# A change to a kernel

A Trainium2 kernel in raw Bass. Each change is traced through the code before it is run; then its result is given, and at the end why.

## The inputs

From the reference program:

~~~python
D_MODEL = 2048
BATCH = 1
SEQ = 256
DEPTH = 1
CHUNK = 64
N_META = 16
Q_BLOCK = 128
N_BRANCH = 2
BRANCH_WIDTH = D_MODEL // 2
HD_A = 128
H_A = BRANCH_WIDTH // HD_A
KV_A = H_A // 2
ROT_A = HD_A // 4
H_IDX = D_MODEL // 128
D_IDX = 64
ROT_IDX = D_IDX // 4
TOPK_MAX = 256
DK_B = 128
H_B = BRANCH_WIDTH // DK_B
DV_B = BRANCH_WIDTH // H_B
ROPE_THETA = 500000.0
EPS = 1e-6
SPLIT_SIZES = (H_A * HD_A, KV_A * HD_A, KV_A * HD_A, BRANCH_WIDTH,
               H_IDX * D_IDX, D_IDX, H_IDX,
               H_B * DK_B, H_B * DK_B, H_B * DV_B, BRANCH_WIDTH,
               N_BRANCH * D_MODEL)
N_IN = sum(SPLIT_SIZES)
GRID_W = 64
CTX_LEN = 256
D_MIX = D_MODEL
HEAD_DIM = 128
NA_WIDTH = D_MIX // 2
NA_HEADS = NA_WIDTH // HEAD_DIM
NA_KH = 8
NA_KW = 16
FN_WIDTH = D_MIX // 4
FN_GROUPS = 4
FN_GROUP_DIM = FN_WIDTH // FN_GROUPS
HY_WIDTH = D_MIX - NA_WIDTH - FN_WIDTH
HY_ORDER = 2
HY_BANDS = 16
HY_EMB = 1 + 2 * HY_BANDS
HY_FILTER_HIDDEN = 64
HY_FAST_DECAY = 0.3
def setup_inputs(seed=0):
    out = dict(first_inputs(seed))
    for name, value in second_inputs(seed + 1).items():
        if name != "x":
            out[name + "_2"] = value
    return out
def setup_inputs(seed=0):
    import zlib
    import numpy as np
    out = dict(_drawn_inputs(seed))
    spreads = {}
    factors = {'hgrn_lb_logits': 8.0,
     'norm_g': 4.465,
     'q_norm_g': 8.0,
     'k_norm_g': 8.0,
     'idx_k_norm_g': 8.0,
     'hgrn_out_norm_g': 21.387,
     'norm1_g_2': 39.354,
     'norm2_g_2': 38.294,
     'na_rpb_2': 200.0,
     'hy_conv_b_2': 200.0,
     'hy_b1_2': 8.0,
     'hy_b2_2': 8.0,
     'hy_freq_2': 8.0,
     'hy_bias_2': 37.088,
     'mix_norm_g_2': 200.0,
     'ffn_conv_b_2': 54.655,
     'final_norm_g_2': 20.584}
    for name, (base, spread) in spreads.items():
        noise = np.random.default_rng([zlib.crc32(name.encode()), seed]).standard_normal(out[name].shape)
        drawn = base * np.exp(spread * noise) if base else spread * noise
        out[name] = jnp.asarray(drawn.astype(out[name].dtype))
    for name, factor in factors.items():
        out[name] = (out[name] * factor).astype(out[name].dtype)
    return out
~~~

## The kernel

This version passes the check below. Parts that the changes do not touch are left out, as marked.

~~~python
import concourse.bass as bass
from concourse import mybir
from contextlib import ExitStack
import numpy as np
D = 2048
KT = D // 128
SEQ = 256
META = 16
T = META + SEQ
TOPK = 64
EPS = 1e-6
NEG = -1e30
GONE = -3e38
UC = 256
UW = KT * UC
HW = UW // 2
C_QA, C_KA, C_VA, C_ZA, C_QI, C_KI = 0, 1024, 1536, 2048, 3072, 4096
C_WI, C_QB, C_FB, C_IB, C_ZB, C_G = 4160, 4176, 5200, 6224, 7248, 8272
V_ADAB, V_NG, V_N1 = 0, 96, 112
V_N2, V_C, V_CC, V_HCW, V_HCB, V_MIX = 128, 144, 160, 176, 212, 224
# ... lines 21 to 28 left out
U0, KIND, NUNITS = {}, {}, 0
UKIND = []
for _n, _k, _c in PHASES:
    U0[_n] = NUNITS
    KIND[_n] = _k
    NUNITS += _c
# ... lines 35 to 41 stand in the diff
def evacuated(u, p):
    return (u - p) // 2 + 1 if u >= p else 0
def program(nc, A, out):
# ... lines 45 to 49 left out
    with ctx:
# ... lines 51 to 53 left out
        def S(name):
            if name not in sems:
                sems[name] = ctx.enter_context(nc.semaphore(name))
            return sems[name]
        raw = [sb(f"raw{i}", [128, UW]) for i in range(2)]
# ... lines 59 to 62 left out
        ada = sb("ada", [128, 8192])
        arena = sb("arena", [128, 21300])
        ident = sb("ident", [128, 128])
        mean1 = sb("mean1", [128, 128])
        cols = sb("cols", [128, V_END])
# ... lines 68 to 70 left out
        small = sb("small", [128, 128])
        modL = sb("modL", [128, 96])
        modC = sb("modC", [128, 32])
        gains = sb("gains", [128, 48])
        silc = sb("silc", [128, 32])
        ps = [ctx.enter_context(nc.psum_tensor(f"ps{i}", [128, 512], F32)) for i in range(8)]
# ... lines 77 to 80 left out
        def RA(a, *shape):
            n = int(np.prod(shape))
            v = ada[:, a:a + n]
            return v.rearrange("p (a b) -> p a b", a=shape[0]) if len(shape) == 2 else v
# ... lines 85 to 90 left out
        projC = R(9408, 3, 1536)
        oT = R(14016, 16 * 256)
# ... lines 93 to 95 left out
        perm = R(18960, 2, 128)
# ... lines 97 to 105 stand in the diff
        vc = R(14336, 2, 1024)
        xs1 = R(4096, 2, D)
        fhT = R(4096, 16 * 256)
        qkT = R(4096, 16 * 256)
        v2 = R(8192, 2, 1024)
# ... lines 111 to 113 left out
        y2a = R(16384, 2, 1024)
# ... lines 115 to 134 left out
        L2, P2, PT2 = RA(3072, 2, 512), RA(4096, 2, 512), RA(5120, 2, 512)
# ... lines 136 to 142 left out
        w_in = A["w_in"].rearrange("l (kt p) n -> p (l kt) n", p=128)
        w_br = A["w_branch"].rearrange("l b (kt p) n -> p (l b kt) n", p=128)
        w_o = A["w_out"].rearrange("l (kt p) n -> p (l kt) n", p=128)
# ... lines 146 to 152 left out
        w_ada = A["ada_w_2"].rearrange("l (kt p) n -> p (l kt) n", p=128)
        w_in2 = A["w_in_2"].rearrange("l (kt p) n -> p (l kt) n", p=128)
# ... lines 155 to 165 left out
        def units(eng, n, body):
            if n >= 4:
                with eng.Fori(0, n // 2) as j:
                    for i in range(2):
                        body(j * 2, i)
                if n % 2:
                    body(n - 1, 0)
            else:
                for i in range(n):
                    body(0, i)
        def stream(eng, split, name, evac, last=False):
            u0, n = U0[name], NU[name]
            def step(base, i):
                split(u0, base, i + 1, KIND[name])
                evac(base, i)
            m = n - 1
            if m >= 4:
                with eng.Fori(0, m // 2) as j:
                    for i in range(2):
                        step(j * 2, i)
                if m % 2:
                    step(m - 1, 0)
            else:
                for k in range(m):
                    step(0, k)
            if not last:
                split(u0 + n, 0, 0, UKIND[u0 + n])
            evac(n - 1 - (n - 1) % 2, (n - 1) % 2)
# ... lines 194 to 213 left out
        def _(sp):
# ... lines 215 to 232 left out
            def load(src, kind, u0, base, i, c):
                p = (u0 + i) % 2
                if u0 + i >= 2:
                    sp.wait_ge(S("split_lo"), base * 2 + 2 * (u0 + i) - 2)
                dst = raw[p][:, :].rearrange("p (kt n) -> p kt n", n=UC)
                sp.dma_start(dst, src[:, :, bass.ds(c, UC)]).then_inc(S(f"loaded{p}"), 16)
# ... lines 239 to 247 left out
            sp.wait_ge(S("split_lo"), 2 * u - 2)
            kv = raw[u % 2][:, :].rearrange("p (kt n) -> p kt n", n=UC)
            for d, c, n in ((0, C_KI, 64), (64, C_KI, 64), (128, C_WI, 16)):
                sp.dma_start(kv[:, :, d:d + n], w_in[:, :, c:c + n]).then_inc(S(f"loaded{u % 2}"), 16)
            for u, n, c0 in ((U0["B"], 2, C_KA), (U0["B"] + 2, 4, C_FB), (U0["C"], 2, C_VA), (U0["C"] + 2, 4, C_IB)):
                units(sp, n, lambda b, i: load(w_in, "Tx", u, b, i, b * UC + (c0 + UC * i)))
# ... lines 254 to 294 stand in the diff
            for dst, src in ((kF, A["k_F"]), (kG, A["k_G"]), (w3[0:64, :], A["hy_w3_2"].rearrange("a k n -> (a k) n")),
# ... lines 296 to 301 left out
                sp.dma_start(dst, src).then_inc(S("fh_in"), 16)
# ... lines 303 to 309 left out
            for rq in range(2):
                for h in range(8):
                    src = bass.AP(rpb.tensor, h * 465 + (5 - rq) * 31 + 15 - 63, [[1, 64], [31, 6], [1, 64]])
# ... lines 313 to 324 left out
            def down(name, c):
                def one(b, i):
                    p = (U0[name] + i) % 2
                    sp.wait_ge(S("split_lo"), b * 2 + 2 * (U0[name] + i) - 2)
                    sp.dma_start(rx(raw[p][:, :], 4), w_dn[:, bass.ds(b * 4 + 4 * i, 4), 1024 * c:1024 * c + 1024])\
                        .then_inc(S(f"loaded{p}"), 16)
# ... lines 331 to 336 left out
            sp.wait_ge(S("out"), 32)
# ... lines 338 to 350 stand in the diff
            def own(name):
                own_n[name] = own_n.get(name, 0) + 1
                act.wait_ge(S(name), own_n[name])
# ... lines 354 to 413 left out
                def f(base, i):
                    p = (U0[name] + i) % 2
                    for h in range(2):
                        act.wait_ge(S("mm_half"), base * 2 + (2 * (U0[name] + i) + h + 1))
                        c = nc.scalar.activation(dst[:, bass.ds(base * (2 * n) + (dst0 + (2 * i + h) * n), n)],
                                                 ps[2 * p + h][:, 0:n], ACT.Copy)
                    c.then_inc(S(f"gemm_free{p}"), 1)
# ... lines 421 to 469 left out
            P = RA(3072 + 544, 2, T)
            L = RA(3072, 2, T)
            PT = RA(4224, 2, 384)
            for a in range(16):
                act.wait_ge(S("at_max"), a + 1)
                if a >= 2:
                    act.wait_ge(S("at_tp"), a - 1)
                nc.scalar.activation(P[:, a % 2, :], L[:, a % 2, :], ACT.Exp, bias=small[:, 8 + a % 2:9 + a % 2],
                                     accum_out=small[:, 10 + a % 2:11 + a % 2]).then_inc(S("at_exp"), 1)
                own("at_exp")
                for b in ([a - 1] if a >= 1 else []) + ([a] if a == 15 else []):
# ... lines 481 to 488 stand in the diff
            own("hg_q")
# ... lines 490 to 493 left out
            nc.scalar.activation(small[:, 16:32], small[:, 16:32], ACT.Exp).then_inc(S("lb_exp"), 1)
# ... lines 495 to 498 left out
            E = R(0, 2048)
# ... lines 500 to 536 left out
            copy_planes(1, R(4096, 4096), lambda q: (wait_evacs(act, U0["E"] + 7), act.wait_ge(S("mm_half"), 2 * U0["F"])))
            nothing = lambda base, i: None
            stream(act, hi, "F", nothing)
            def ev_N(dst, name, dst0=0):
                def f(base, i):
                    p = (U0[name] + i) % 2
                    act.wait_ge(S("mm_half"), base * 2 + (2 * (U0[name] + i) + 2))
                    for t in range(2):
                        c = nc.scalar.activation(dst[:, t, bass.ds(base * UC + (dst0 + UC * i), UC)], ps[2 * p + t][:, 0:UC], ACT.Copy)
                    c.then_inc(S(f"gemm_free{p}"), 1)
                return f
# ... lines 548 to 554 stand in the diff
            wait_evacs(act, U0["F"] + 7)
            for t in range(2):
                rms(5 + t, x1[:, t, :], 128, D, scr2)
            planes(2, lambda kt: gains[:, kt:kt + 1], lambda kt: modL[:, kt:kt + 1], 256)
            stream(act, hi, "I1", ev_T(fhT, "I1", 256))
            wait_evacs(act, U0["I1"] + 7)
# ... lines 561 to 586 left out
            stream(act, hi, "I2", ev_T(qkT, "I2", 256))
            stream(act, hi, "J", ev_N(v2, "J"))
            def pt2(b):
# ... lines 590 to 596 stand in the diff
                if a >= 2:
                    act.wait_ge(S("na_tp"), a - 1)
                    act.wait_ge(S("na_inv"), a - 1)
                nc.scalar.activation(P2[:, a % 2, :], L2[:, a % 2, :], ACT.Exp, bias=small[:, 8 + a % 2:9 + a % 2],
                                     accum_out=small[:, 10 + a % 2:11 + a % 2]).then_inc(S("na_exp"), 1)
# ... lines 602 to 605 left out
            act.wait_ge(S("na_out"), 16)
# ... lines 607 to 641 left out
        def _(dve):
            own_n = {}
            def own(name):
                own_n[name] = own_n.get(name, 0) + 1
                dve.wait_ge(S(name), own_n[name])
            n_chain = [0]
            def chain(ins):
                n_chain[0] += 1
# ... lines 650 to 656 stand in the diff
                p = (u0 + i) % 2
                if kind == "DN":
                    dve.wait_ge(S("dn_hi"), base + (u0 + i - U0["M0"] + 1))
                    v.tensor_tensor(plo[:, 4 * p:4 * p + 4, 0:256], rx(actT[:, bass.ds(base * 1024 + 1024 * i, 1024)], 4),
                                    phi[:, 4 * p:4 * p + 4, 0:256].bitcast(F32), ALU.subtract).then_inc(S("dn_lo"), 1)
                for h in range(2):
                    dve.wait_ge(S("split_hi"), base * 2 + (2 * (u0 + i) + h + 1))
                    v.tensor_tensor(sview(kind, wlo[h], h), wview(kind, raw[p], h),
                                    sview(kind, whi[h], h).bitcast(F32), ALU.subtract).then_inc(S("split_lo"), 1)
# ... lines 666 to 676 left out
            def copy_planes(s, src):
                for q in range(4):
                    dve.wait_ge(S("cp_hi"), 4 * s + q + 1)
                    v.tensor_tensor(plo[:, 4 * q:4 * q + 4, 0:256], rx(src[:, 1024 * q:1024 * q + 1024], 4),
                                    phi[:, 4 * q:4 * q + 4, 0:256].bitcast(F32), ALU.subtract).then_inc(S("cp_lo"), 1)
# ... lines 682 to 686 left out
            none = lambda base, i: None
# ... lines 688 to 693 stand in the diff
            rt = RA(2048, 2, 512)
# ... lines 695 to 720 left out
            for qt in range(2):
                for h in range(16):
# ... lines 723 to 726 left out
                    v.scalar_tensor_tensor(sc, rl[:, s % 2, :], wi[:, qt, h:h + 1], adm[:, qt, :] if h == 0 else sc,
                                           ALU.mult, ALU.add).then_inc(S("ix_acc"), 1)
                    own("ix_acc")
                dve.wait_ge(S("ix_acc"), 16 * qt + 16)
                for _r in range(TOPK // 8):
                    chain(v.max(m8, sc))
# ... lines 733 to 738 stand in the diff
            dve.wait_ge(S("sel"), 2)
# ... lines 740 to 746 stand in the diff
                if a >= 2:
                    dve.wait_ge(S("at_exp"), a - 1)
                chain(v.scalar_tensor_tensor(L[:, a % 2, :], ps[4 + a % 2][:, 0:T], scale, selb[:, a // 8, :], ALU.mult, ALU.add))
                v.reduce_max(small[:, 8 + a % 2:9 + a % 2], L[:, a % 2, :], AX, negate=True).then_inc(S("at_max"), 1)
                own("at_max")
            def norm_p(a):
                dve.wait_ge(S("at_exp"), a + 1)
                chain(v.reciprocal(small[:, 12:13], small[:, 10 + a % 2:11 + a % 2]))
                v.tensor_scalar(P[:, a % 2, :], P[:, a % 2, :], small[:, 12:13], None, ALU.mult).then_inc(S("at_norm"), 1)
                own("at_norm")
            for a in range(16):
# ... lines 758 to 768 stand in the diff
            v.tensor_tensor(small[:, 24:32], l1, small[:, 40:48], ALU.subtract).then_inc(S("lb_diff"), 1)
# ... lines 770 to 782 left out
            G = R(0, 8, T)
            rst = R(3200, T)
            bx = RA(6144, 2048)
# ... lines 786 to 795 left out
            Qt, Kt, attn = RA(0, 2048), RA(2048, 2048), RA(4096, 2048)
            E = R(0, 2048)
            lvl = R(2176, 8, 128).bitcast(I32)
            chain(v.memset(attn, 0.0))
# ... lines 800 to 832 stand in the diff
            v.tensor_tensor(KD[:, :, 0:META], bm3, bm3[:, :, META - 1:META].to_broadcast([128, 8, META]), ALU.subtract)
            v.tensor_tensor(KD[:, :, META:144], bx3[:, :, 0:128], bx3[:, :, 127:128].to_broadcast([128, 8, 128]), ALU.subtract)\
# ... lines 835 to 840 left out
            v.tensor_tensor(Qt, q, E, ALU.mult).then_inc(S("q_in"), 1)
# ... lines 842 to 845 left out
            for h in range(8):
                dve.wait_ge(S("kd_mm"), h + 1)
                chain(v.tensor_copy(S1[:, h, :], ps[6 + h % 2][:, 0:128]))
                v.scalar_tensor_tensor(S2[:, h, :], S1[:, h, :], rx(E, 8)[:, h, 127:128], ps[6 + h % 2][:, 128:256],
                                       ALU.mult, ALU.add).then_inc(S("state"), 1)
                own("state")
            for g in range(4):
                dve.wait_ge(S("hg_root"), g + 1)
                w = slice(2048 + 512 * g, 2560 + 512 * g)
                chain(v.reciprocal(RA(4096 + 512 * g, 512), RA(2048 + 512 * g, 512)))
# ... lines 856 to 902 stand in the diff
                w = slice(1024 * c, 1024 * c + 1024)
                v.tensor_tensor(oT[:, w], oT[:, w], gz[:, w], ALU.mult).then_inc(S("y_done"), 1)
# ... lines 905 to 907 left out
            def merge(base, i):
                p = (U0["E"] + i) % 2
                for h in range(2):
                    dve.wait_ge(S("mm_half"), base * 2 + (2 * (U0["E"] + i) + h + 1))
                    ga = gz[:, bass.ds(base * 512 + (4096 + 256 * (2 * i + h)), 256)]
                    gb = gz[:, bass.ds(base * 512 + (8192 + 256 * (2 * i + h)), 256)]
                    v.tensor_tensor(ga, ga, ps[2 * p + h][:, 0:256], ALU.mult)
                    v.tensor_tensor(gb, gb, ps[2 * p + h][:, 256:512], ALU.mult).then_inc(S("gated"), 1)
# ... lines 916 to 924 stand in the diff
            def resid(base, i):
                p = (U0["F"] + i) % 2
                dve.wait_ge(S("mm_half"), base * 2 + (2 * (U0["F"] + i) + 2))
                for t in range(2):
# ... lines 929 to 945 stand in the diff
            stream(dve, lo, "I1", none)
# ... lines 947 to 1032 left out
            def na_logits(a):
                qt, h = a // 8, a % 8
# ... lines 1035 to 1038 left out
                chain(v.scalar_tensor_tensor(rx(L2[:, a % 2, 0:256], 4), rx(ps[4 + a % 2][:, 0:256], 4), scale, U[:, e0:e0 + 4, :], ALU.mult, ALU.add))
                chain(v.tensor_scalar(L2[:, a % 2, 256:512], ps[4 + a % 2][:, 256:512], scale, None, ALU.mult))
                v.reduce_max(small[:, 8 + a % 2:9 + a % 2], L2[:, a % 2, :], AX, negate=True).then_inc(S("na_max"), 1)
# ... lines 1042 to 1064 stand in the diff
                    if n >= 2:
                        dve.wait_ge(S("sp_mm"), n - 1)
# ... lines 1067 to 1130 left out
        def _(pe):
# ... lines 1132 to 1192 left out
            def phase(name, c0):
                units(pe, NU[name], lambda b, i: unit(KIND[name], c0, U0[name], b, i))
            def down(name, c):
                def one(b, i, first=False, final=False):
                    unit("DN", c, U0[name], b, i, first, final)
                one(0, 0, first=True)
                with pe.Fori(0, 4) as j:
                    for i in range(2):
# ... lines 1201 to 1214 stand in the diff
                        pe.wait_ge(S("pl_tmp"), 16 * s + kt - 3)
# ... lines 1216 to 1222 left out
            for t, (c0, n) in enumerate(VEC_TILES):
                nc.tensor.transpose(ps[4 + t][:, 0:n], vecs[0:n, t, :], ident[0:n, 0:n]).then_inc(S("vec_tp"), 1)
# ... lines 1225 to 1228 left out
            phase("A", META)
            phase("K", META)
# ... lines 1231 to 1236 stand in the diff
            def turn(c):
# ... lines 1238 to 1243 left out
            for c in range(13):
                if c < NNORM:
# ... lines 1246 to 1248 left out
                        pe.wait_ge(S("nk_root"), c - 1)
# ... lines 1250 to 1255 stand in the diff
                qt, h = s // 16, s % 16
                r = slice(64 * (h % 2), 64 * (h % 2) + 64)
                if s >= 4:
# ... lines 1259 to 1264 stand in the diff
            PT = RA(4224, 2, 384)
            def qk(a):
                qt, h = a // 8, a % 8
                if a >= 2:
# ... lines 1269 to 1296 stand in the diff
                    pe.wait_ge(S("lv_qk"), l + 1)
                for g in range(4):
                    if l >= 1:
                        pe.wait_ge(S("lv_sel"), 4 * (l - 1) + g + 1)
                    c, h0 = g % 2, 4 * (g // 2)
                    for h in range(h0, h0 + 4):
                        w = slice(256 * h + 128 * c, 256 * h + 128 * c + 128)
                        kk = Kt[:, w] if l < 7 else f[:, T * h + META + 128 * c:T * h + META + 128 * c + 128]
# ... lines 1305 to 1312 stand in the diff
                if h >= 2:
                    pe.wait_ge(S("kd_t"), h - 1)
                nc.tensor.transpose(ps[4 + h % 2][0:META, 0:128], KD[:, h, 0:META], ident[:, :])
                nc.tensor.transpose(ps[4 + h % 2][:, 128:256], KD[:, h, META:144], ident[:, :]).then_inc(S("kd_tp"), 1)
# ... lines 1317 to 1329 left out
            for g in range(4):
                for h in (2 * g, 2 * g + 1):
                    for c in range(2):
# ... lines 1333 to 1336 left out
                        mm(o, (S2 if c else S1)[:, h, :], Qt[:, 256 * h + 128 * c:256 * h + 128 * c + 128], start=False, stop=True)\
                            .then_inc(S("hg_mm"), 1)
# ... lines 1339 to 1353 stand in the diff
            pe.wait_ge(S("mod_set"), 5)
            planes(1, rows(ctxr))
# ... lines 1356 to 1362 stand in the diff
            pe.wait_ge(S("pl_lo"), 48)
            phase("I1", 0)
            for j in range(12):
# ... lines 1366 to 1369 left out
                nc.tensor.transpose(ps[4 + j % 4][:, 128:256], cv[:, j % 2, 128:256], ident[:, :]).then_inc(S("hy_tp"), 1)
# ... lines 1371 to 1421 left out
            def qk2(a):
                qt, h = a // 8, a % 8
# ... lines 1424 to 1429 left out
            for c in range(6):
                if c >= 4:
# ... lines 1432 to 1456 stand in the diff
                    mm(ps[4 + j // 4][:, 128 * (j % 4):128 * (j % 4) + 128], mean1[:, :], diag[:, j % 2, :], start=True, stop=True)\
                        .then_inc(S("sp_mm"), 1)
            pe.wait_ge(S("na_out"), 16)
# ... lines 1460 to 1474 left out
def constants():
# ... lines 1476 to 1515 left out
    F = np.concatenate([c, s], 1)
    K["k_F"] = np.ascontiguousarray(F.reshape(2, 128, 512).transpose(1, 0, 2)).astype(f)
    G = 2 * F.T / 512
# ... lines 1519 to 1569 left out
~~~

## The check

Each version is built for the chip and then run in the instruction-level simulator with its race detector on. The run must end, and the outputs must be finite and agree with the reference within bounds. A version can fail by a data race, a semaphore race, a deadlock, NaN or inf, wrong values, a read of memory that it has not written, or a refusal by the build. The simulator fills memory that was never written with NaN and refuses most reads of bytes that still belong to an earlier tile.

## Change 1, to the kernel above

~~~diff
--- before.py
+++ after.py
@@ -35,7 +35,8 @@
     UKIND += [_k] * _c
 NU = {n: c for n, _, c in PHASES}
 DMAS = [3 if k == "K" else 1 for k in UKIND]
-LOADS = [sum(DMAS[v] for v in range(u % 2, u + 1, 2)) for u in range(NUNITS)]
+ADA_UNITS = 48
+LOADS = [sum(DMAS[v] for v in range(u % 2, u + 1, 2)) + (ADA_UNITS // 2 if u > U0["D0"] else 0) for u in range(NUNITS)]
 FF = 5632
 SECTIONS = 6
 SH1, SC1, G1, SH2, SC2, G2 = range(SECTIONS)
@@ -97,9 +98,6 @@
         rope = R(19216, 4, T)
         gz = R(0, 48 * 256)
         x1 = R(0, 2, D)
-        ada_slot = [RA(0, D), RA(D, D)]
-        acc = [RA(2 * D, D), RA(3 * D, D)]
-        ACC = [0, 0, 0, 1, 0, 1]
         ctxr = R(8192, 2, D)
         scr2 = R(16384, D)
         kcT = R(12288, 8 * 256)
@@ -254,41 +252,41 @@
                 if u == U0["C"]:
                     adm = RA(0, 2, T)
                     sp.dma_start(adm, A["k_adm"]).then_inc(S("adm_in"), 16)
-            def load_ada(sec, kt0, base, i):
-                for a in range(2):
-                    n0 = 16 * sec + kt0 + 2 * i + a
-                    if n0 >= 2:
-                        sp.wait_ge(S("ada_acc"), base * 2 + n0)
-                    sp.dma_start(ada_slot[a].unsqueeze(1), w_ada[:, bass.ds(base * 2 + (kt0 + 2 * i + a), 1), D * sec:D * sec + D])\
-                        .then_inc(S(f"ada_in{a}"), 16)
-            for i in range(2):
-                load(w_in, "Tx", U0["D0"], 0, i, C_ZA + UC * i)
+            def load_ada(base, i):
+                if isinstance(base, int) and base == 0:
+                    sp.wait_ge(S("split_lo"), 2 * U0["D0"] + 2 * i)
+                else:
+                    sp.wait_ge(S("ada_mm"), base * 2 + (2 * i - 2))
+                sec, kp = (base + i) // 8, (base + i) % 8
+                sp.dma_start(raw[i][:, :].rearrange("p (kt n) -> p kt n", n=D), w_ada[:, 2 * kp:2 * kp + 2, D * sec:D * sec + D])\
+                    .then_inc(S(f"loaded{i}"), 16)
+            load(w_in, "Tx", U0["D0"], 0, 0, C_ZA)
+            for k in range(0, 16, 2):
+                for i in range(2):
+                    load_ada(k, i)
             sp.wait_ge(S("att_out"), 16)
             sp.dma_start(R(2176, 8 * 128).bitcast(I32), A["k_lvl"]).then_inc(S("hg_in"), 16)
             sp.dma_start(R(3200, T), A["k_rst"]).then_inc(S("hg_in"), 16)
-            sp.wait_ge(S("hg_done"), 4)
-            for i in range(2):
-                load_ada(0, 0, 0, i)
-            for i in range(2, 8):
+            for k in range(16, ADA_UNITS, 2):
+                for i in range(2):
+                    load_ada(k, i)
+            sp.wait_ge(S("ada_mm"), 2 * ADA_UNITS)
+            for i in range(1, 8):
                 load(w_in, "Tx", U0["D0"], 0, i, (C_ZA if i < 4 else C_ZB - 4 * UC) + UC * i)
-                load_ada(0, 0, 0, i)
-            def phase(src, name, c0, sec=None, kt0=0):
-                def one(b, i):
-                    load(src, "", U0[name], b, i, b * UC + (c0 + UC * i))
-                    if sec is not None:
-                        load_ada(sec, kt0, b, i)
-                units(sp, NU[name], one)
-            phase(w_in, "D1", C_G, 1)
-            phase(w_in, "D2", C_G + 2048, 2)
-            phase(w_br, "E", 0, 3)
+            def phase(src, name, c0):
+                units(sp, NU[name], lambda b, i: load(src, "", U0[name], b, i, b * UC + (c0 + UC * i)))
+            phase(w_in, "D1", C_G)
+            phase(w_in, "D2", C_G + 2048)
+            phase(w_br, "E", 0)
             sp.wait_ge(S("y_done"), 4)
             sp.dma_start(x1, A["x"].rearrange("b (t p) n -> p (b t) n", p=128)).then_inc(S("x_again"), 16)
-            phase(w_o, "F", 0, 4)
+            phase(w_o, "F", 0)
             wait_evacs(sp, U0["E"] + 7)
             sp.dma_start(ctxr, A["ctx_2"].rearrange("b (t p) n -> p (b t) n", p=128)).then_inc(S("ctx_in"), 16)
-            phase(w_in2, "G", 1024, 5)
-            phase(w_in2, "H", 2048, 5, 8)
-            units(sp, 2, lambda b, i: load(w_in2, "", U0["I1"], b, i, b * UC + (3072 + UC * i)))
+            phase(w_in2, "G", 1024)
+            phase(w_in2, "H", 2048)
+            for i in range(2):
+                load(w_in2, "", U0["I1"], 0, i, 3072 + UC * i)
             sp.wait_ge(S("pl_tp"), 16 * 3)
             def row(v):
                 return v.rearrange("a (b n) -> (a b) n", b=1)
@@ -338,13 +336,6 @@
         @block.gpsimd
         def _(pool):
             nc.gpsimd.memset(mean1[:, :], 1.0 / 128).then_inc(S("mean1_set"), 1)
-            pool.wait_ge(S("hg_done"), 4)
-            for a in range(2):
-                nc.gpsimd.memset(acc[a], 0.0).then_inc(S("acc_zero"), 1)
-            for sec in range(4):
-                pool.wait_ge(S("ada_red"), sec + 1)
-                for a in ((0, 1) if sec < 2 else (ACC[sec],)):
-                    nc.gpsimd.memset(acc[a], 0.0).then_inc(S("acc_zero"), 1)
         @block.scalar
         def _(act):
             own_n = {}
@@ -481,8 +472,8 @@
                     act.wait_ge(S("at_tp"), b + 1)
                     if b >= 2:
                         act.wait_ge(S("at_pv"), b - 1)
-                    nc.scalar.activation(PT[0:META, b % 2, 0:128], ps[6][0:META, 0:128], ACT.Copy)
-                    nc.scalar.activation(PT[:, b % 2, 128:384], ps[6][:, 128:384], ACT.Copy).then_inc(S("at_pt"), 1)
+                    nc.scalar.activation(PT[0:META, b % 2, 0:128], ps[6 + b % 2][0:META, 0:128], ACT.Copy)
+                    nc.scalar.activation(PT[:, b % 2, 128:384], ps[6 + b % 2][:, 128:384], ACT.Copy).then_inc(S("at_pt"), 1)
                     own("at_pt")
             act.wait_ge(S("att_out"), 16)
             nc.scalar.activation(projA[:, 4096:6144], projA[:, 4096:6144], ACT.Silu).then_inc(S("hg_q"), 1)
@@ -548,7 +539,7 @@
             act.wait_ge(S("ctx_in"), 16)
             for t in range(2):
                 rms(3 + t, ctxr[:, t, :], 128, D, scr2)
-            act.wait_ge(S("gains_set"), 2)
+            act.wait_ge(S("gains_set"), 3)
             planes(1, lambda kt: gains[:, 16 + kt:17 + kt], lambda kt: modC[:, kt:kt + 1], 256)
             stream(act, hi, "G", ev_T(kcT, "G", 256))
             stream(act, hi, "H", ev_N(vc, "H"))
@@ -590,7 +581,7 @@
                 act.wait_ge(S("na_tp"), b + 1)
                 if b >= 2:
                     act.wait_ge(S("na_pv"), b - 1)
-                nc.scalar.activation(PT2[:, b % 2, :], ps[6][:, :], ACT.Copy).then_inc(S("na_pt"), 1)
+                nc.scalar.activation(PT2[:, b % 2, :], ps[6 + b % 2][:, :], ACT.Copy).then_inc(S("na_pt"), 1)
                 own("na_pt")
             for a in range(16):
                 act.wait_ge(S("na_max"), a + 1)
@@ -650,7 +641,6 @@
                 ins.then_inc(S("dve_chain"), 1)
                 dve.wait_ge(S("dve_chain"), n_chain[0])
             v = nc.vector
-            v.memset(small[:, 1:2], 1.0).then_inc(S("ada_acc"), 1)
             v.memset(small[:, 0:1], EPS).then_inc(S("eps_set"), 1)
             own("eps_set")
             def lo(u0, base, i, kind):
@@ -688,6 +678,16 @@
             lo(0, 0, 0, "Tx")
             for ph in ("A", "K", "B", "C"):
                 stream(dve, lo, ph, none)
+            def modulation(sec):
+                dve.wait_ge(S("ada_mm"), 16 * (sec + 1))
+                w = slice(16 * sec, 16 * sec + 16)
+                o = ps[2 + sec % 2][:, 0:32].rearrange("p (j two) -> p j two", two=2)
+                b = cols[:, V_ADAB + 16 * sec:V_ADAB + 16 * sec + 16]
+                if sec < 2:
+                    v.tensor_tensor(modC[:, w], o[:, :, 1], b, ALU.add).then_inc(S("modc_set"), 1)
+                    own("modc_set")
+                v.tensor_tensor(modL[:, w], o[:, :, 0], b, ALU.add).then_inc(S("mod_set"), 1)
+                own("mod_set")
             wait_evacs(dve, U0["D0"] - 1)
             dve.wait_ge(S("rope_in"), 32)
             dve.wait_ge(S("idxk_in"), 32)
@@ -733,6 +733,7 @@
                     chain(v.match_replace(sc, m8, sc, GONE))
                 v.tensor_scalar(selb[:, qt, :], sc, GONE / 1.5, NEG, ALU.is_gt, ALU.mult).then_inc(S("sel"), 1)
                 own("sel")
+            modulation(0)
             L = RA(3072, 2, T)
             P = RA(3072 + 544, 2, T)
             scale = 128 ** -0.5
@@ -740,7 +741,7 @@
             def att_out(a):
                 qt, h = a // 8, a % 8
                 dve.wait_ge(S("at_pv"), a + 1)
-                v.tensor_copy(oT[:, 256 * h + 128 * qt:256 * h + 128 * qt + 128], ps[7][:, 0:128]).then_inc(S("att_out"), 1)
+                v.tensor_copy(oT[:, 256 * h + 128 * qt:256 * h + 128 * qt + 128], ps[a % 2][:, 0:128]).then_inc(S("att_out"), 1)
                 own("att_out")
             def logits(a):
                 dve.wait_ge(S("at_qk"), a + 1)
@@ -758,11 +759,14 @@
                 logits(a)
                 if a >= 1:
                     norm_p(a - 1)
-                if a >= 2:
-                    att_out(a - 2)
+                if a >= 3:
+                    att_out(a - 3)
+                if a == 8:
+                    modulation(1)
             norm_p(15)
-            att_out(14)
-            att_out(15)
+            for a in (13, 14, 15):
+                att_out(a)
+            modulation(2)
             l0, l1 = cols[:, V_LB:V_LB + 8], cols[:, V_LB + 8:V_LB + 16]
             chain(v.tensor_tensor(small[:, 40:48], l0, l1, ALU.max))
             chain(v.tensor_tensor(small[:, 16:24], l0, small[:, 40:48], ALU.subtract))
@@ -800,33 +804,38 @@
             chain(v.memset(Qt, 0.0))
             chain(v.memset(Kt, 0.0))
             dve.wait_ge(S("hg_q"), 1)
+            def halves(t, m):
+                return t.rearrange("p (n two m) -> p n two m", two=2, m=m)
+            def distances(l):
+                m = 64 >> l
+                bv, ev = halves(bx, m), halves(E, m)
+                anc = bv[:, :, 0, m - 1:m].to_broadcast([128, 2048 // (2 * m), m])
+                v.tensor_tensor(ev[:, :, 1, :], bv[:, :, 1, :], anc, ALU.subtract)
+                v.tensor_tensor(ev[:, :, 0, :], anc, bv[:, :, 0, :], ALU.subtract).then_inc(S("lv_diff"), 1)
+            distances(0)
             for l in range(8):
-                m = 64 >> l
                 if l < 7:
-                    nb = 256 // (2 * m)
-                    bv = bx.rearrange("p (n two m) -> p n two m", two=2, m=m)
-                    ev = E.rearrange("p (n two m) -> p n two m", two=2, m=m)
-                    anc = bv[:, :, 0, m - 1:m].to_broadcast([128, 8 * nb, m])
-                    v.tensor_tensor(ev[:, :, 1, :], bv[:, :, 1, :], anc, ALU.subtract)
-                    v.tensor_tensor(ev[:, :, 0, :], anc, bv[:, :, 0, :], ALU.subtract).then_inc(S("lv_diff"), 1)
-                    own("lv_diff")
+                    m = 64 >> l
                     dve.wait_ge(S("lv_exp"), l + 1)
                     if l >= 1:
                         dve.wait_ge(S("lv_mm"), 4 * l)
-                    qv = q.rearrange("p (n two m) -> p n two m", two=2, m=m)
-                    Qv = Qt.rearrange("p (n two m) -> p n two m", two=2, m=m)
                     Kv = Kt.rearrange("p (h n two m) -> p h n two m", h=8, two=2, m=m)
                     kv = kx.rearrange("p h (n two m) -> p h n two m", two=2, m=m)
                     e4 = E.rearrange("p (h n two m) -> p h n two m", h=8, two=2, m=m)
-                    v.tensor_tensor(Qv[:, :, 1, :], qv[:, :, 1, :], ev[:, :, 1, :], ALU.mult)
+                    v.tensor_tensor(halves(Qt, m)[:, :, 1, :], halves(q, m)[:, :, 1, :], halves(E, m)[:, :, 1, :], ALU.mult)
                     v.tensor_tensor(Kv[:, :, :, 0, :], kv[:, :, :, 0, :], e4[:, :, :, 0, :], ALU.mult).then_inc(S("lv_qk"), 1)
                     own("lv_qk")
+                    if l < 6:
+                        distances(l + 1)
                 for g in range(4):
                     dve.wait_ge(S("lv_mm"), 4 * l + g + 1)
                     at = rx(attn[:, 512 * g:512 * g + 512], 4)
                     v.copy_predicated(at, lvl[:, l, :].unsqueeze(1).to_broadcast([128, 4, 128]), rx(ps[4 + g][:, :], 4))\
                         .then_inc(S("lv_sel"), 1)
-                    own("lv_sel")
+                    if g == 3:
+                        dve.wait_ge(S("lv_sel"), 4 * l + 4)
+                if l == 4:
+                    modulation(3)
             KD = RA(2048, 8, 144)
             bm3, bx3 = rx(bm, 8), rx(bx, 8)
             dve.wait_ge(S("lv_mm"), 32)
@@ -856,47 +865,14 @@
                 v.scalar_tensor_tensor(oT[:, w], oT[:, w], cols[:, V_ON:V_ON + 1], RA(4096 + 512 * g, 512),
                                        ALU.mult, ALU.mult).then_inc(S("hg_done"), 1)
                 own("hg_done")
-            def ada_step(sec, kt0=0):
-                def f(base, i):
-                    for a in range(2):
-                        n0 = 16 * sec + kt0 + 2 * i + a
-                        k = base * 2 + (kt0 + 2 * i + a)
-                        dve.wait_ge(S(f"ada_in{a}"), base * 16 + 16 * ((n0 - a) // 2 + 1))
-                        dve.wait_ge(S("ada_acc"), base * 2 + (n0 + 1))
-                        if sec < 2:
-                            v.scalar_tensor_tensor(acc[1], ada_slot[a], silc[:, bass.ds(k + 16, 1)], acc[1], ALU.mult, ALU.add)
-                        v.scalar_tensor_tensor(acc[ACC[sec]], ada_slot[a], silc[:, bass.ds(k, 1)], acc[ACC[sec]], ALU.mult, ALU.add)\
-                            .then_inc(S("ada_acc"), 1)
-                return f
-            def both(f, g):
-                def r(base, i):
-                    f(base, i)
-                    g(base, i)
-                return r
-            ZEROED = [2, 4, 6, 6, 7, 8]
-            def modulation(sec):
-                dve.wait_ge(S("ada_red"), sec + 1)
-                w = slice(16 * sec, 16 * sec + 16)
-                if sec < 2:
-                    v.tensor_tensor(modC[:, w], ps[5][:, 0:16], cols[:, V_ADAB + 16 * sec:V_ADAB + 16 * sec + 16], ALU.add)
-                v.tensor_tensor(modL[:, w], ps[4][:, 0:16], cols[:, V_ADAB + 16 * sec:V_ADAB + 16 * sec + 16], ALU.add)\
-                    .then_inc(S("mod_set"), 1)
-                own("mod_set")
-            dve.wait_ge(S("silc_set"), 1)
-            dve.wait_ge(S("acc_zero"), ZEROED[0])
-            stream(dve, lo, "D0", ada_step(0))
-            modulation(0)
-            dve.wait_ge(S("acc_zero"), ZEROED[1])
-            stream(dve, lo, "D1", ada_step(1))
-            modulation(1)
-            v.scalar_tensor_tensor(gains[:, 0:16], modL[:, 16:32], 1.0, cols[:, V_N1:V_N1 + 16], ALU.add, ALU.mult).then_inc(S("gains_set"), 1)
-            own("gains_set")
-            v.scalar_tensor_tensor(gains[:, 16:32], modC[:, 16:32], 1.0, cols[:, V_N1:V_N1 + 16], ALU.add, ALU.mult).then_inc(S("gains_set"), 1)
-            own("gains_set")
-            dve.wait_ge(S("acc_zero"), ZEROED[2])
-            stream(dve, lo, "D2", ada_step(2))
-            modulation(2)
-            dve.wait_ge(S("acc_zero"), ZEROED[3])
+            for sec in (4, 5):
+                modulation(sec)
+            for o, m, w in ((0, modL[:, 16:32], V_N1), (16, modC[:, 16:32], V_N1), (32, modL[:, 64:80], V_N2)):
+                v.scalar_tensor_tensor(gains[:, o:o + 16], m, 1.0, cols[:, w:w + 16], ALU.add, ALU.mult).then_inc(S("gains_set"), 1)
+                own("gains_set")
+            stream(dve, lo, "D0", none)
+            stream(dve, lo, "D1", none)
+            stream(dve, lo, "D2", none)
             dve.wait_ge(S("gz_act"), 1)
             dve.wait_ge(S("hg_done"), 4)
             for c in range(4):
@@ -916,9 +892,7 @@
                     dve.wait_ge(S("gated"), base * 2 + (2 * i + h + 1))
                     m = v.tensor_tensor(ga, ga, gb, ALU.add)
                 m.then_inc(S(f"gemm_free{p}"), 1)
-            stream(dve, lo, "E", both(merge, ada_step(3)))
-            modulation(3)
-            dve.wait_ge(S("acc_zero"), ZEROED[4])
+            stream(dve, lo, "E", merge)
             wait_evacs(dve, U0["E"] + 7)
             copy_planes(1, R(4096, 4096))
             dve.wait_ge(S("x_again"), 16)
@@ -929,17 +903,12 @@
                     c = x1[:, t, bass.ds(base * UC + UC * i, UC)]
                     m = v.tensor_tensor(c, c, ps[2 * p + t][:, 0:UC], ALU.add)
                 m.then_inc(S(f"gemm_free{p}"), 1)
-            stream(dve, lo, "F", both(resid, ada_step(4)))
-            modulation(4)
-            v.scalar_tensor_tensor(gains[:, 32:48], modL[:, 64:80], 1.0, cols[:, V_N2:V_N2 + 16], ALU.add, ALU.mult).then_inc(S("gains_set"), 1)
-            own("gains_set")
-            dve.wait_ge(S("acc_zero"), ZEROED[5])
+            stream(dve, lo, "F", resid)
             for t in range(2):
                 normed(3 + t, ctxr[:, t, :], ctxr[:, t, :], 128)
             planes(1, 256)
-            stream(dve, lo, "G", ada_step(5))
-            stream(dve, lo, "H", ada_step(5, 8))
-            modulation(5)
+            stream(dve, lo, "G", none)
+            stream(dve, lo, "H", none)
             for t in range(2):
                 normed(5 + t, xs1[:, t, :], x1[:, t, :], 128)
             planes(2, 256)
@@ -1042,23 +1011,23 @@
                 own("na_max")
             def na_inv(a):
                 dve.wait_ge(S("na_exp"), a + 1)
-                v.reciprocal(small[:, 12 + a % 2:13 + a % 2], small[:, 10 + a % 2:11 + a % 2]).then_inc(S("na_inv"), 1)
+                v.reciprocal(small[:, 96 + a % 4:97 + a % 4], small[:, 10 + a % 2:11 + a % 2]).then_inc(S("na_inv"), 1)
                 own("na_inv")
             def na_out(a):
                 qt, h = a // 8, a % 8
                 dve.wait_ge(S("na_pv"), a + 1)
-                v.tensor_scalar(y2a[:, qt, 128 * h:128 * h + 128], ps[7][:, 0:128], small[:, 12 + a % 2:13 + a % 2], None, ALU.mult)\
+                v.tensor_scalar(y2a[:, qt, 128 * h:128 * h + 128], ps[a % 2][:, 0:128], small[:, 96 + a % 4:97 + a % 4], None, ALU.mult)\
                     .then_inc(S("na_out"), 1)
                 own("na_out")
             for a in range(16):
                 na_logits(a)
-                if a >= 2:
-                    na_out(a - 2)
                 if a >= 1:
                     na_inv(a - 1)
-            na_out(14)
+                if a >= 3:
+                    na_out(a - 3)
             na_inv(15)
-            na_out(15)
+            for a in (13, 14, 15):
+                na_out(a)
             def spread(k, sec):
                 for j in range(16):
                     n = 16 * k + j
@@ -1201,14 +1170,22 @@
                         one(j * 2, i + 1)
                 one(0, 9)
                 one(0, 10, final=True)
-            def reduce(sec):
-                pe.wait_ge(S("ada_acc"), 16 * sec + 17)
-                if sec:
-                    pe.wait_ge(S("mod_set"), sec)
-                for a, b in (((1, 5), (0, 4)) if sec < 2 else ((ACC[sec], 4),)):
+            n_ada = [0]
+            def ada(n=1):
+                for _n in range(n):
+                    k, a = n_ada[0] // 2, n_ada[0] % 2
+                    if k >= ADA_UNITS:
+                        return
+                    n_ada[0] += 1
+                    sec, kt = k // 8, 2 * (k % 8) + a
+                    if a == 0:
+                        pe.wait_ge(S(f"loaded{k % 2}"), 16 * (LOADS[U0["D0"] - 1 + k % 2] + k // 2 + 1))
+                    if kt == 0 and sec >= 2:
+                        pe.wait_ge(S("mod_set"), sec - 1)
                     for j in range(16):
-                        l = mm(ps[b][:, j:j + 1], acc[a][:, 128 * j:128 * j + 128], small[:, 1:2], start=True, stop=True)
-                l.then_inc(S("ada_red"), 1)
+                        l = mm(ps[2 + sec % 2][:, 2 * j:2 * j + 2], raw[k % 2][:, D * a + 128 * j:D * a + 128 * j + 128],
+                               silc[:, kt:kt + 17:16], start=kt == 0 and j == 0, stop=kt == KT - 1 and j == 15, skip_group_check=True)
+                    l.then_inc(S("ada_mm"), 1)
             def planes(s, srcs):
                 for kt in range(KT):
                     if kt >= 4:
@@ -1231,6 +1208,7 @@
             phase("B", META)
             phase("C", META)
             wait_evacs(pe, U0["D0"] - 1)
+            pe.wait_ge(S("silc_set"), 1)
             pe.wait_ge(S("rope_in"), 32)
             pe.wait_ge(S("mean1_set"), 1)
             sq = RA(1024, 2, 512)
@@ -1250,6 +1228,7 @@
                     mm(ps[4 + c % 2][:, 0:w], mean1[:, :], sq[:, c % 2, 0:w], start=True, stop=True).then_inc(S("nk_mean"), 1)
                 if c >= 1:
                     turn(c - 1)
+                ada()
             turn(12)
             pe.wait_ge(S("nk_turned"), 13)
             for s in range(32):
@@ -1259,6 +1238,8 @@
                     pe.wait_ge(S("ix_relu"), s - 3)
                 qi = projA[r, 256 * (h // 2) + 128 * qt:256 * (h // 2) + 128 * qt + 128]
                 mm(ps[4 + s % 4][:, 0:T], qi, kiT[r, :], start=True, stop=True).then_inc(S("ix_mm"), 1)
+                if s % 3 == 2:
+                    ada()
             pe.wait_ge(S("ix_relu"), 32)
             L = RA(3072, 2, T)
             P = RA(3072 + 544, 2, T)
@@ -1269,28 +1250,37 @@
                     pe.wait_ge(S("at_max"), a - 1)
                 qa = projA[:, 2048 + 256 * h + 128 * qt:2048 + 256 * h + 128 * qt + 128]
                 mm(ps[4 + a % 2][:, 0:T], qa, projB[:, T * (h // 2):T * (h // 2) + T], start=True, stop=True).then_inc(S("at_qk"), 1)
+            def pv(a):
+                h = a % 8
+                pe.wait_ge(S("at_pt"), a + 1)
+                if a >= 2:
+                    pe.wait_ge(S("att_out"), a - 1)
+                g = slice(128 * (h // 2), 128 * (h // 2) + 128)
+                o = ps[a % 2][:, 0:128]
+                mm(o, projC[0:META, 0, g], PT[0:META, a % 2, 0:128], start=True, stop=False)
+                mm(o, projC[:, 1, g], PT[:, a % 2, 128:256], start=False, stop=False)
+                mm(o, projC[:, 2, g], PT[:, a % 2, 256:384], start=False, stop=True).then_inc(S("at_pv"), 1)
+            ada(2)
             qk(0)
             for a in range(16):
-                qt, h = a // 8, a % 8
                 if a + 1 < 16:
                     qk(a + 1)
+                ada()
                 pe.wait_ge(S("at_norm"), a + 1)
+                if a >= 2:
+                    pe.wait_ge(S("at_pt"), a - 1)
+                b = 6 + a % 2
+                nc.tensor.transpose(ps[b][0:META, 0:128], P[:, a % 2, 0:META], ident[:, :])
+                nc.tensor.transpose(ps[b][:, 128:256], P[:, a % 2, META:144], ident[:, :])
+                nc.tensor.transpose(ps[b][:, 256:384], P[:, a % 2, 144:T], ident[:, :]).then_inc(S("at_tp"), 1)
                 if a >= 1:
-                    pe.wait_ge(S("at_pt"), a)
-                nc.tensor.transpose(ps[6][0:META, 0:128], P[:, a % 2, 0:META], ident[:, :])
-                nc.tensor.transpose(ps[6][:, 128:256], P[:, a % 2, META:144], ident[:, :])
-                nc.tensor.transpose(ps[6][:, 256:384], P[:, a % 2, 144:T], ident[:, :]).then_inc(S("at_tp"), 1)
-                pe.wait_ge(S("at_pt"), a + 1)
-                if a >= 1:
-                    pe.wait_ge(S("att_out"), a)
-                g = slice(128 * (h // 2), 128 * (h // 2) + 128)
-                mm(ps[7][:, 0:128], projC[0:META, 0, g], PT[0:META, a % 2, 0:128], start=True, stop=False)
-                mm(ps[7][:, 0:128], projC[:, 1, g], PT[:, a % 2, 128:256], start=False, stop=False)
-                mm(ps[7][:, 0:128], projC[:, 2, g], PT[:, a % 2, 256:384], start=False, stop=True).then_inc(S("at_pv"), 1)
+                    pv(a - 1)
+            pv(15)
             pe.wait_ge(S("att_out"), 16)
             Qt, Kt, attn = RA(0, 2048), RA(2048, 2048), RA(4096, 2048)
             q = projA[:, 4096:6144]
             f = projB[:, 4 * T:12 * T]
+            ada(12)
             pe.wait_ge(S("hg_q"), 1)
             for l in range(8):
                 if l < 7:
@@ -1305,8 +1295,10 @@
                         qq = Qt[:, w] if l < 7 else q[:, w]
                         x = mm(ps[4 + g][:, 128 * (h - h0):128 * (h - h0) + 128], kk, qq, start=True, stop=True)
                     x.then_inc(S("lv_mm"), 1)
+                ada(3)
             KD = RA(2048, 8, 144)
             KDT = R(2176, 2, 256)
+            ada(6)
             pe.wait_ge(S("kd"), 1)
             pe.wait_ge(S("lv_sel"), 32)
             def kdt(h):
@@ -1339,15 +1331,14 @@
             for g in range(4):
                 pe.wait_ge(S("hg_sq"), g + 1)
                 mm(ps[4 + g][:, :], mean1[:, :], RA(512 * g, 512), start=True, stop=True).then_inc(S("hg_mean"), 1)
-            for sec, ph in enumerate(("D0", "D1", "D2")):
+            ada(2 * ADA_UNITS)
+            pe.wait_ge(S("mod_set"), SECTIONS)
+            for ph in ("D0", "D1", "D2"):
                 phase(ph, META)
-                reduce(sec)
             pe.wait_ge(S("cp_lo"), 4)
             phase("E", 0)
-            reduce(3)
             pe.wait_ge(S("cp_lo"), 8)
             phase("F", 0)
-            reduce(4)
             def rows(src):
                 return lambda kt: [(src[:, t, 128 * kt:128 * kt + 128], 128) for t in range(2)]
             pe.wait_ge(S("rows_normed"), 5)
@@ -1356,7 +1347,6 @@
             pe.wait_ge(S("pl_lo"), 32)
             phase("G", 0)
             phase("H", 0)
-            reduce(5)
             pe.wait_ge(S("rows_normed"), 7)
             pe.wait_ge(S("mod_set"), 6)
             planes(2, rows(xs1))
@@ -1432,25 +1422,29 @@
                     pe.wait_ge(S("bias_set"), c - 3)
                 mm(ps[4 + c % 4][:, :], flip, Uraw[:, 8 * c:8 * c + 8, :], start=True, stop=True).then_inc(S("flipped"), 1)
             pe.wait_ge(S("bias_set"), 6)
+            def pv2(a):
+                h = a % 8
+                pe.wait_ge(S("na_pt"), a + 1)
+                if a >= 2:
+                    pe.wait_ge(S("na_out"), a - 1)
+                g = slice(128 * h, 128 * h + 128)
+                for kt in range(4):
+                    l = mm(ps[a % 2][:, 0:128], PT2[:, a % 2, 128 * kt:128 * kt + 128], (v2 if kt < 2 else vc)[:, kt % 2, g],
+                           start=kt == 0, stop=kt == 3)
+                l.then_inc(S("na_pv"), 1)
             qk2(0)
             for a in range(16):
-                qt, h = a // 8, a % 8
                 if a + 1 < 16:
                     qk2(a + 1)
                 pe.wait_ge(S("na_exp"), a + 1)
+                if a >= 2:
+                    pe.wait_ge(S("na_pt"), a - 1)
+                for kt in range(4):
+                    l = nc.tensor.transpose(ps[6 + a % 2][:, 128 * kt:128 * kt + 128], P2[:, a % 2, 128 * kt:128 * kt + 128], ident[:, :])
+                l.then_inc(S("na_tp"), 1)
                 if a >= 1:
-                    pe.wait_ge(S("na_pt"), a)
-                for kt in range(4):
-                    l = nc.tensor.transpose(ps[6][:, 128 * kt:128 * kt + 128], P2[:, a % 2, 128 * kt:128 * kt + 128], ident[:, :])
-                l.then_inc(S("na_tp"), 1)
-                pe.wait_ge(S("na_pt"), a + 1)
-                if a >= 1:
-                    pe.wait_ge(S("na_out"), a)
-                g = slice(128 * h, 128 * h + 128)
-                for kt in range(4):
-                    l = mm(ps[7][:, 0:128], PT2[:, a % 2, 128 * kt:128 * kt + 128], (v2 if kt < 2 else vc)[:, kt % 2, g],
-                           start=kt == 0, stop=kt == 3)
-                l.then_inc(S("na_pv"), 1)
+                    pv2(a - 1)
+            pv2(15)
             def spread(k):
                 for j in range(16):
                     pe.wait_ge(S("diag"), 16 * k + j + 1)
~~~

### Trace

1. The hunks, in order.
- `LOADS` gains 24 for every `u > U0["D0"]`; `ada_slot`, `acc` and `ACC` go.
- SP: `load_ada` fills `raw[i]` with two kt rows, counts on `loaded{i}`, waits on `split_lo` or `ada_mm`. Only D0 unit 0 loads first; units 1 to 7 follow `ada_mm >= 96`.
- Pool: the `acc_zero` memsets go.
- ACT: PT copies read `ps[6 + b % 2]`; `gains_set` 2 becomes 3; the same bank change in `pt2`.
- DVE: the memset of `small[:, 1:2]` goes; `modulation` reads `ps[2 + sec % 2]` and is called early; `att_out` reads `ps[a % 2]` at lag 3; `distances` is hoisted; the `lv_sel` wait only at g == 3; gains are grouped; `na_inv` uses `small[:, 96:100]`.
- PE: `ada()` replaces `reduce`; `silc_set` wait; `pv` and `pv2` at lag 1 into `ps[a % 2]`; `mod_set >= 6` before D0.

2. Counts on `loaded`. Let u = U0["D0"]. The index `U0["D0"] - 1 + k % 2` selects LOADS[u-1] for `raw[0]` and LOADS[u] for `raw[1]`. This fits an odd u: D0 unit 0 sits in `raw[1]`. `PHASES` is left out, so the parity is not printed. With u odd, ada k=0 is DMA number LOADS[u-1]+1 on `loaded0` and k=1 is number LOADS[u]+1 on `loaded1`, matching `+ k // 2 + 1`. Each parity takes 24 ada DMAs, the 24 added for later units.

3. Reuse of `raw` by the first two ada loads. k=0 waits `split_lo >= 2u` (unit u-1 split); k=1 waits `2u + 2` (unit u split). `stream(dve, lo, "C", none)` ends with `split(u0 + n, 0, 0, ...)`, so unit u is split before the attention code and both values arrive.

4. Reuse of `raw` from k=2 on. The SP calls `load_ada(k, i)` with `base` even, and waits `ada_mm >= base * 2 + (2 * i - 2)`, which is 2·unit − 2. The PE makes two `ada` steps per unit: `k, a = n_ada[0] // 2, n_ada[0] % 2`, each ending in `l.then_inc(S("ada_mm"), 1)`. Unit m is finished at 2m + 2.
- Unit 2 (base 2, i 0): waits 2, overwrites `raw[0]`, last read by unit 0, finished at 2.
- Unit 3 (base 2, i 1): waits 4, unit 1 finished at 4.
- Unit 24: waits 46, unit 22 finished at 46.
- Unit 47: waits 92, unit 45 finished at 92.
Does one increment cover all sixteen matmuls? The Trainium skill, "TensorE: Matmul & The Clock Gate", states that matmuls start and end in program order, so it does. D0 unit 1 loads only after 96.

5. Can the ada chain lock? PE step counts: 13 in the `c` loop; s = 2, 5, …, 29 gives 10 more (23); `ada(2)` gives 25; attention adds 16 (41); `ada(12)` gives 53; eight levels of 3 give 77; `ada(6)` gives 83; the rest to 96.
- The SP holds units 16 onward behind `att_out >= 16`. Unit 16 is step 32. Attention trip a issues step index 25 + a, so trip a = 7 issues index 32: k = 16, a = 0, waiting on `loaded0` for unit 16.
- SP text: `for k in range(0, 16, 2)` loads units 0 to 15, then `sp.wait_ge(S("att_out"), 16)`, then `for k in range(16, ADA_UNITS, 2)`.
- The counts are rechecked: `for c in range(13)` has `ada()` at loop level, 13 steps. `s % 3 == 2` over 0 to 31 hits 2, 5, 8, 11, 14, 17, 20, 23, 26, 29: ten. `ada(2)` leaves `n_ada` at 25. Trip 0 runs index 25, trip 6 index 31 (k = 15, a = 1), trip 7 index 32.
- The early return needs `k >= ADA_UNITS`, 48, and does not apply.

6. Following trip 7. The PE executes `pe.wait_ge(S("loaded0"), 16 * (LOADS[u-1] + 8 + 1))`. The SP has issued eight ada DMAs on `loaded0` (units 0, 2, …, 14), so the semaphore stands at 16·(LOADS[u-1] + 8). The ninth comes only after `att_out >= 16`. `att_out(a)` waits `at_pv >= a + 1`, and `at_pv` comes from `pv`, on the PE behind the wait. Before trip 7's `ada()`, the PE has run `pv(0)` to `pv(5)`, so `att_out` reaches at most 6. The cycle is PE waits on SP, SP waits on DVE, DVE waits on PE.
If u were even, `loaded0` would hold LOADS[u] + 8 DMAs; the relation to LOADS[u-1] is then different, but unit 16's bytes still cannot arrive before `att_out` is 16. The index expression and the two `split_lo` values point to odd u.
The DVE placement agrees with a PE that passes step 32 inside attention: `modulation(1)` at a == 8 needs `ada_mm >= 32`, and `modulation(2)` after the loop needs 48. The SP loop bound of 16 units covers 32 steps only, while the PE needs 41, units 0 to 20, before `pv(15)`.

7. Is anything met earlier? `modulation(0)` waits `ada_mm >= 16`, reached within the index loop, and reads `ps[2]`. The PE from step 16 writes `ps[3]`, a different bank. The next write to `ps[2]` is step 32, guarded by `mod_set >= 1`. `modC` and `modL` are different buffers, and each add is followed by `own`.

8. The matmul operands. The stationary is a 128×128 slice of `raw` in SBUF; offsets reach `2048 + 1920 + 128 = 4096 = UW`. `silc[:, kt:kt + 17:16]` picks columns kt and kt+16, at most 31 of 32. The output is two fp32 columns of PSUM. `silc` is read after `silc_set >= 1`. `start` is set only on the first matmul of the bank; the Trainium skill, "PSUM — Partial Sum Buffer", gives this as a working idiom for disjoint columns, since the other first writes find cleared bits and overwrite. The body of `mm` is left out.

9. First attention trips. `pv(0)` writes `ps[0]` after `wait_evacs(pe, U0["D0"] - 1)` and `at_pt >= 1`. Transposes into `ps[6 + a % 2]` wait `at_pt >= a - 1`, the copy of trip a−2 from that bank. `pv(a)` waits `att_out >= a - 1`, the read of `ps[a % 2]` from trip a−2. On the DVE, `att_out(a - 3)` runs in trip a after `norm_p(a - 1)`; `pv(a-1)` in PE trip a needs `att_out(a - 3)`, which follows `logits(a)`, and `qk(a)` was issued a trip earlier. These orders hold up to trip 7.

10. Later places, briefly. `distances(l + 1)` rewrites `E` after `own("lv_qk")`, the increment being on the second multiply only. `small[:, 96 + a % 4]` has four slots for a gap of two trips between `na_inv` and `na_out`. `gains_set >= 3` is met by the three grouped writes. All lie beyond the point in step 6.

11. Weighing. The early `raw` reuse and the bank changes are closed by printed waits. The wait at PE step 32 depends on a DMA that the SP issues only after `att_out >= 16`, and that value needs PE work behind the wait. This holds on every schedule and precedes all of step 10. The version is expected to stop in attention trip 7 with a deadlock.

Verdict before the run: it deadlocks (chance of passing: 3 in 100).

### Result

The version deadlocked.

~~~text
DeadlockException: Deadlock detected!
simulate(): machine quiescent with 5 timeline(s) still parked — deadlock:
  Core 0: DVE waits for PE, PE waits for SP, SP waits for DVE.
  The program has branches, so an instruction said to be still to come may never run.
  Core 0: DVE is stuck at I-3920 (EventSemaphore, just before kernel.py:750): at_qk (Sem202) is 9 and must be >= 10. PE I-7740 (Matmult, kernel.py:1252) would add 1, but comes 25 instructions after I-7712, where PE is stuck; 6 more instructions would add to it.
  Core 0: PE is stuck at I-7712 (EventSemaphore, just before kernel.py:1186): loaded0 (Sem104) is 368 and must be >= 384. SP I-246 (DMACopy, kernel.py:261) would add 16, but comes 2 instructions after I-243, where SP is stuck; 37 more instructions would add to it.
  Core 0: SP is stuck at I-243 (DMACopy, kernel.py:268): att_out (Sem110) is 6 and must be >= 16. DVE I-3931 (TensorCopy, kernel.py:744) would add 1, but comes 7 instructions after I-3920, where DVE is stuck; 9 more instructions would add to it.
  Core 0: PL is stuck at I-13033 (EventSemaphore, just after kernel.py:338): barrier_Pool_Activation_PE_DVE_SP_gather (Sem96) is 0 and must be >= 4. SP I-13030 (Drain, just after kernel.py:334) would add 1, but comes 212 instructions after I-243, where SP is stuck; 3 more instructions would add to it.
  Core 0: ACT is stuck at I-1425 (EventSemaphore, just before kernel.py:475): at_tp (Sem147) is 7 and must be >= 8. PE I-7733 (Matmult, kernel.py:1275) would add 1, but comes 20 instructions after I-7712, where PE is stuck; 8 more instructions would add to it.
~~~

## Trying a fix

Step 6 found it. PE's missing 384 on loaded0 is unit 16's DMA; SP stands at att_out 6 of 16, and DVE at at_qk 9 of 10 behind PE. Repair: SP must issue units 0 to 20 (41 steps) before that wait; 22 keeps pairs whole, and unit 21 needs only ada_mm 40.

~~~diff
--- before.py
+++ after.py
@@ -262,5 +262,5 @@
                     .then_inc(S(f"loaded{i}"), 16)
             load(w_in, "Tx", U0["D0"], 0, 0, C_ZA)
-            for k in range(0, 16, 2):
+            for k in range(0, 22, 2):
                 for i in range(2):
                     load_ada(k, i)
@@ -268,5 +268,5 @@
             sp.dma_start(R(2176, 8 * 128).bitcast(I32), A["k_lvl"]).then_inc(S("hg_in"), 16)
             sp.dma_start(R(3200, T), A["k_rst"]).then_inc(S("hg_in"), 16)
-            for k in range(16, ADA_UNITS, 2):
+            for k in range(22, ADA_UNITS, 2):
                 for i in range(2):
                     load_ada(k, i)
~~~

Attention ends at 41 ada steps, so every load it needs now precedes the att_out wait, and unit 21's wait for 40 is met inside it. Unit 22 waits for 42, which ada(12) supplies after att_out 16. Later mod_set waits follow finished sections, and the load counts are unchanged. The risk is a second fault beyond trip 7, in the level loop, the D0 restart or the later attention, where left-out lines matter. Chance of passing: 77 in 100.

The patched version passed the check.

The pass confirms that the cycle is gone and that no second fault stopped the run; the patched version was not run on a chip. The patch cures the fault and gives up no part of the change. The `hg_in` DMAs now follow unit 21's wait for `ada_mm` 40, but trip 14 supplies that before `att_out` can reach 16, so no effective order is added.

## Why change 1 failed

The deciding rule comes from the code: every unit that the PE consumes before `pv(15)` must be issued ahead of the SP's `att_out` wait. Before the change, `load_ada` and the DVE's `ada_step` both stood behind `hg_done`, so nothing in attention needed these loads. The cycle stands in the program's own waits, so a chip would hang too (not run); the Trainium skill, "Debugging Trainium Hangs", lists unsatisfiable semaphore waits as a cause of hangs.

The trace in hindsight. Steps 5 and 6 decided it, and both hold. Step 2 inferred an odd `U0["D0"]` with `PHASES` left out; the shortfall of exactly one DMA on `loaded0` agrees with it. Step 8 rested on the unprinted `mm`, step 9 on the unprinted `wait_evacs`. Step 10 passed over briefly the rewrite of `E` by `distances(l + 1)` with an increment on the second multiply only; the patched version keeps those lines and passed, so the simulator does not object, and the chip is not run.

To carry over. When work is spread in steps over one engine's loops and its DMAs are issued on a queue that pauses at a wait, count the steps consumed before that wait's producer runs and compare them with the loads issued ahead of the wait.
